# A change to a kernel

A Trainium2 kernel in raw Bass. Each change is traced through the code before it is run; then its result is given, and at the end why.

## The inputs

From the reference program:

~~~python
D_MODEL = 2048
BATCH = 1
SEQ = 256
DEPTH = 2
N_EVEN = (DEPTH + 1) // 2
N_ODD = DEPTH // 2
EPS = 1e-6
DA_WIDTH = D_MODEL // 2
DA_HEADS = 8
DA_HEAD_DIM = DA_WIDTH // DA_HEADS // 2
DA_V_DIM = 2 * DA_HEAD_DIM
ROPE_DIM = DA_HEAD_DIM // 4
ROPE_THETA = 500000.0
Q_BLOCK = 128
RW_WIDTH = D_MODEL // 2
RW_HEAD = 64
RW_HEADS = RW_WIDTH // RW_HEAD
DECAY_LORA = 64
AAA_LORA = 64
GATE_LORA = 32
RW_IN = 3 * RW_WIDTH + DECAY_LORA + AAA_LORA + GATE_LORA
RW_GN_EPS = 64e-5
EVEN_IN = 3 * DA_WIDTH + RW_IN
EVEN_OUT = DA_WIDTH + RW_WIDTH
HG_EXPAND = 128
HG_HEADS = D_MODEL // HG_EXPAND
HG_HEAD_DIM = D_MODEL // HG_HEADS
HG_CHUNK = 64
ODD_IN = 4 * D_MODEL
FFN_HIDDEN = -(-8 * D_MODEL // (3 * 256)) * 256
kernel_name = "hybrid_diffattn_rwkv7_hgrn2_swiglu"
_drawn_inputs = setup_inputs
def setup_inputs(seed: int = 0) -> dict:
    key = jax.random.key(seed)
    ks = iter(list(jax.random.split(key, 32)))
    nrm = lambda shape, scale: jax.random.normal(next(ks), shape, jnp.float32) * scale
    gain = lambda shape: 1.0 + nrm(shape, 0.02)
    D = D_MODEL
    return {
        "x": nrm((BATCH, SEQ, D), 1.0),
        "attn_norm_g": gain((DEPTH, D)),
        "ffn_norm_g": gain((DEPTH, D)),
        "final_norm_g": gain((D,)),
        "even_w_in": nrm((N_EVEN, D, EVEN_IN), D ** -0.5),
        "even_w_out": nrm((N_EVEN, EVEN_OUT, D), EVEN_OUT ** -0.5),
        "da_lambda": nrm((N_EVEN, 4, DA_HEAD_DIM), 0.1),
        "da_subln_g": gain((N_EVEN, DA_V_DIM)),
        "rw_mu": jax.random.uniform(next(ks), (N_EVEN, RW_IN), jnp.float32),
        "rw_w0": jax.random.uniform(next(ks), (N_EVEN, RW_WIDTH), jnp.float32, minval=-6.5, maxval=-1.5),
        "rw_w_up": nrm((N_EVEN, DECAY_LORA, RW_WIDTH), 0.1 * DECAY_LORA ** -0.5),
        "rw_a0": nrm((N_EVEN, RW_WIDTH), 0.1),
        "rw_a_up": nrm((N_EVEN, AAA_LORA, RW_WIDTH), 0.5 * AAA_LORA ** -0.5),
        "rw_g_up": nrm((N_EVEN, GATE_LORA, RW_WIDTH), GATE_LORA ** -0.5),
        "rw_k_k": 0.85 + nrm((N_EVEN, RW_WIDTH), 0.02),
        "rw_k_a": gain((N_EVEN, RW_WIDTH)),
        "rw_r_k": nrm((N_EVEN, RW_HEADS, RW_HEAD), 0.1),
        "rw_ln_w": gain((N_EVEN, RW_WIDTH)),
        "rw_ln_b": nrm((N_EVEN, RW_WIDTH), 0.01),
        "odd_w_in": nrm((N_ODD, D, ODD_IN), D ** -0.5),
        "odd_w_out": nrm((N_ODD, D, D), D ** -0.5),
        "hg_lower_bound": nrm((DEPTH, D), 1.0),
        "hg_norm_g": gain((N_ODD, HG_HEAD_DIM)),
        "ffn_w_gate": nrm((DEPTH, D, FFN_HIDDEN), D ** -0.5),
        "ffn_w_up": nrm((DEPTH, D, FFN_HIDDEN), D ** -0.5),
        "ffn_w_down": nrm((DEPTH, FFN_HIDDEN, D), FFN_HIDDEN ** -0.5),
    }
def setup_inputs(seed=0):
    import zlib
    import numpy as np
    out = dict(_drawn_inputs(seed))
    spreads = {}
    factors = {'ffn_norm_g': 2.744,
     'final_norm_g': 2.94,
     'da_subln_g': 3.776,
     'rw_w_up': 8.0,
     'rw_a0': 2.874,
     'rw_k_k': 7.378,
     'rw_k_a': 5.749,
     'rw_ln_w': 6.233,
     'rw_ln_b': 8.0,
     'hg_norm_g': 7.559}
    for name, (base, spread) in spreads.items():
        noise = np.random.default_rng([zlib.crc32(name.encode()), seed]).standard_normal(out[name].shape)
        drawn = base * np.exp(spread * noise) if base else spread * noise
        out[name] = __import__('jax').numpy.asarray(drawn.astype(out[name].dtype))
    for name, factor in factors.items():
        out[name] = (out[name] * factor).astype(out[name].dtype)
    return out
~~~

## The kernel

This version passes the check below. Parts that the changes do not touch are left out, as marked.

~~~python
from contextlib import ExitStack
import math
import numpy as np
import concourse.bass as bass
from concourse import mybir
F32 = mybir.dt.float32
F32R = mybir.dt.float32r
ACT = mybir.ActivationFunctionType
ALU = mybir.AluOpType
AX = mybir.AxisListType
P = 128
D = 2048
T = 256
KT = D // P
NRW = 8
NHG = 16
FB = 44
# ... lines 18 to 21 left out
HALF = KT // 2
LEVELS = 7
LAM_INIT = 0.8 - 0.6 * math.exp(0.0)
NEG_EXP_HALF = -math.exp(-0.5)
LOG_SHIFT = 24
C_ONES, C_HEAD, C_ROT = 0, 128, 256
# ... lines 28 to 38 stand in the diff
G_LB0, G_LB1 = 80, 96
G_SUB, G_HGN, G_MUW, G_MUG = 112, 113, 114, 115
G_LAM = 116
NG = G_LAM + 256
def shape_constants():
    c = np.zeros((P, C_END), np.float32)
    i = np.arange(P)
    c[:, C_ID:C_ID + P] = np.eye(P)
# ... lines 47 to 52 left out
    s, t = i[:, None], i[None, :]
    for l in range(LEVELS):
# ... lines 55 to 62 stand in the diff
    ang = (np.arange(T, dtype=np.float32)[None, :] * inv[:, None]).astype(np.float32)
    c[:, C_COS:C_COS + T] = 1.0
    for comp in range(2):
        for half in range(2):
            r = 64 * comp + 8 * half
            c[r:r + 8, C_COS:C_COS + T] = np.cos(ang)
            c[r:r + 8, C_SIN:C_SIN + T] = np.sin(ang)
    low = np.where(i[None, :] <= i[:, None], 0.0, -1e30)
    c[:, C_CAUSAL:C_CAUSAL + P] = low
    c[:, C_CAUSAL + 2 * P:C_CAUSAL + 3 * P] = low
    return c
def build(nc, xT, w_even, w_even_out, w_odd, w_odd_out, w_gu, w_down, consts, gains, par, par_ln, wa_up, g_up, out):
    with ExitStack() as ctx:
# ... lines 76 to 83 left out
        ms = sb("mix_split", [P, KT, 2, T], F32R)
        hh, hl = hs[:, :, 0], hs[:, :, 1]
        mh, ml = ms[:, :, 0], ms[:, :, 1]
        cst = sb("constants_sb", [P, C_END])
        gn = sb("gains_sb", [P, NG])
# ... lines 89 to 95 stand in the diff
            n = int(np.prod(shape))
            ap = arena[:, used[0]:used[0] + n]
            used[0] += n
            assert used[0] <= ARENA, used[0]
            if len(shape) == 2:
                ap = ap.rearrange("p (a b) -> p a b", b=shape[1])
            if len(shape) == 3:
                ap = ap.rearrange("p (a b c) -> p a b c", b=shape[1], c=shape[2])
            return ap
        def flat(ap):
            return ap.rearrange("p a b -> p (a b)")
        def bc(ap, n):
            return ap.unsqueeze(1).broadcast_to([P, n, ap.shape[1]])
# ... lines 109 to 115 left out
        e2 = take(2, P)
        AR = take(2, 2, P)
# ... lines 118 to 128 stand in the diff
        S0 = take(P)
        yc = take(4, 64)
# ... lines 131 to 133 left out
        otmp = take(T)
# ... lines 135 to 144 left out
        prob = take(2, 3 * P)
# ... lines 146 to 149 left out
        atmp = take(T)
# ... lines 151 to 173 left out
        used[0] = ARENA - 5 * T
        nsq = take(4, T)
        nss = take(T)
        ident = cst[:, C_ID:C_ID + P]
        ones = cst[:, C_ONES:C_ONES + P]
        head_ones = cst[:, C_HEAD:C_HEAD + P]
# ... lines 180 to 185 stand in the diff
        omka = small[:, 12:13]
        nbm = small[:, 13:15]
# ... lines 188 to 202 left out
        pm = ctx.enter_context(nc.psum_tensor("mixer_banks", [P, 6 * 512], F32))
        def bank(b, n=1):
            return pm[:, b * 512:(b + n) * 512]
# ... lines 206 to 211 left out
        S = {}
        for group in (
            "consts_in gains_in x_in0 x_in1 x_in2 x_in3 credits sq sq_sum sq_total norm_ln norm_rstd h32 h_high h_low out_done",
            "lam_dve lam_act",
            "dve_once low_mixed low_acts even_scaled",
# ... lines 217 to 227 stand in the diff
            for name in group.split():
                S[name] = sem(name)
# ... lines 230 to 232 left out
        class Block:
            def __init__(self, base, i=None, step=0, kt=KT):
                self.kt = kt
# ... lines 236 to 238 left out
            def load(self, sp, src):
                sp.wait_ge(low_done, 2 * self.n + 2)
                sp.dma_start(raw[:, self.raw, 0:self.kt], src).then_inc(landed[self.raw], 16)
            def high(self, act, half):
                ks = slice(half * HALF, half * HALF + HALF)
                act.wait_ge(landed[self.raw], self.loads * 16)
                act.wait_ge(half_done, 2 * self.n + half + 1)
                act.activation(wh[:, self.res, ks], raw[:, self.raw, ks], ACT.Copy).then_inc(high_done, 1)
            def low(self, dve, half):
                ks = slice(half * HALF, half * HALF + HALF)
                dve.wait_ge(high_done, 2 * self.n + half + 1)
                dve.tensor_tensor(wl[:, self.res, ks], raw[:, self.raw, ks],
                                  wh[:, self.res, ks].bitcast(F32), ALU.subtract).then_inc(low_done, 1)
            def tile(self, pe, k, split, incs=(1, 1)):
                if k % HALF == 0:
                    pe.wait_ge(low_done, 2 * self.n + k // HALF + 1 + 2 * RAW)
                if k == 0:
                    pe.wait_ge(evac_done, self.n + 1)
                stop = k == self.kt - 1
                pe.matmul(acc[self.acc][:, 0:2 * T], wh[:, self.res, k], flat(split[:, k]), start=k == 0, stop=stop)
                last = pe.matmul(acc[self.acc][:, 0:T], wl[:, self.res, k], split[:, k, 0], start=False, stop=stop,
                                 skip_group_check=True)
                if k % HALF == HALF - 1 or k == self.kt - 1:
                    if incs[k // HALF]:
                        last.then_inc(half_done, incs[k // HALF])
            def run(self, pe, ks, split):
                half = ks[0] // HALF
                begins = ks[0] % HALF == 0
                if begins:
                    pe.wait_ge(high_done, 2 * self.n + half + 1)
                if ks[0] == 0:
                    pe.wait_ge(evac_done, self.n + 1)
                for k in ks:
                    pe.matmul(acc[self.acc][:, 0:2 * T], wh[:, self.res, k], flat(split[:, k]), start=k == 0, stop=k == self.kt - 1)
                if begins:
                    pe.wait_ge(low_done, 2 * self.n + half + 1 + 2 * RAW)
                for k in ks:
                    last = pe.matmul(acc[self.acc][:, 0:T], wl[:, self.res, k], split[:, k, 0], start=False, stop=k == self.kt - 1,
                                     skip_group_check=True)
                if ks[-1] % HALF == HALF - 1 or ks[-1] == self.kt - 1:
                    last.then_inc(half_done, 1)
            def products(self, pe, half, split):
                self.run(pe, range(half * HALF, min(self.kt, half * HALF + HALF)), split)
# ... lines 282 to 289 left out
        LOWRANK = 0
        EVEN = 2
        EVEN_OUT = EVEN + 6 * NRW
        FFN = []
        n = EVEN_OUT + KT
        for layer in range(2):
            at = []
# ... lines 297 to 300 left out
            if layer == 0:
                ODD = n
                ODD_OUT = ODD + 4 * NHG
                n = ODD_OUT + KT
        TOTAL = n
        def even_block(j, i=None):
            return lambda u: Block(EVEN + 6 * j + 6 + u, i, 12)
# ... lines 308 to 311 left out
        def _(sp):
# ... lines 313 to 321 left out
            sp.dma_start(cst[:, C_HEAD:], consts[:, C_HEAD:]).then_inc(S["consts_in"], 16)
# ... lines 323 to 333 left out
            def ffn(layer):
                first = 0
# ... lines 336 to 356 left out
        def _(pool):
# ... lines 358 to 360 left out
            def add_squares(m, rounds):
                pool.memset(nss, 0.0).then_inc(S["sq_sum"], 1)
                with pool.Fori(0, rounds) as i:
                    for u in range(4):
                        pool.wait_ge(S["sq"], m * KT + 4 * i + u + 1)
                        pool.wait_ge(S["sq_sum"], m * (KT + 1) + 4 * i + u + 1)
                        pool.tensor_tensor(nss, nss, nsq[:, u], ALU.add).then_inc(S["sq_sum"], 1)
            def even_step(j, more=True):
                def scale_next(u):
                    if more or u < 0:
                        scale(EVEN + 6 * j + 6 + u, even_dst[u], "even_scaled")
                scale_next(-1)
                pool.wait_ge(S["even_scaled"], 6 * j + 7)
                pool.wait_ge(S["at_end"], j + 1)
# ... lines 375 to 387 stand in the diff
                pool.wait_ge(S["norm_rstd"], 2 + 2 * layer)
                first = FB * layer
                for m, (gate_up, down) in zip(PASSES, FFN[layer]):
                    with pool.Fori(0, m // 2) as i:
                        for b in range(2):
                            scale(Block(gate_up + 2 * b, i, 4).n, gate32[:, b], "gate_scaled")
                            pool.wait_ge(S["hid_silu"], first + 2 * i + b + 1)
                            pool.tensor_tensor(sil[:, b], sil[:, b], nrs, ALU.mult).then_inc(S["hid_scaled"], 1)
                    first += m
# ... lines 397 to 408 left out
            waits(pool, NRW + 1, "rw_end", "at_end")
# ... lines 410 to 422 left out
        def _(act):
# ... lines 424 to 428 left out
            def high_part(k, gain):
                act.activation(hh[:, k], x[:, k], ACT.Copy, scale=gain).then_inc(S["h_high"], 1)
# ... lines 431 to 456 left out
            act.activation(thw[64:128], xm[64:128, 0], ACT.Copy).then_inc(S["low_acts"], 1)
# ... lines 458 to 461 left out
            def even_step(j, block, more=True):
# ... lines 463 to 485 left out
                act.activation(flat(Vn), bank(4)[:, 256:512], ACT.Copy).then_inc(S["rw_vn"], 1)
                high(5)
                if more:
# ... lines 489 to 499 stand in the diff
                    for c in range(2):
                        n = 2 * q + c
                        act.activation(prob[:, c, cols], prob[:, c, cols], ACT.Exp, bias=anb[:, n:n + 1], scale=0.125,
# ... lines 503 to 506 left out
                act.activation(flat(avn), bank(4)[:, 0:256], ACT.Copy).then_inc(S["at_vn"], 1)
                act.wait_ge(S["at_wT"], j + 1)
                act.activation(wt, bank(3)[:, 0:384], ACT.Copy).then_inc(S["at_wt"], 1)
# ... lines 510 to 519 left out
                act.activation(ars, aln, ACT.Exp, scale=-0.5, bias=c_ln08).then_inc(S["at_rs"], 1)
                high(11)
                z_copy(5)
                act.wait_ge(S["rw_kbT"], j + 1)
                act.activation(flat(kbn), bank(5)[:, 0:256], ACT.Copy).then_inc(S["rw_kbn"], 1)
                high(12)
                z_copy(6)
                act.wait_ge(S["rw_R0"], j + 1)
                act.activation(nR[:, 0], bank(5)[:, 256:384], ACT.Copy, scale=-1.0).then_inc(S["rw_nR0"], 1)
                act.wait_ge(S["rw_U0"], j + 1)
                act.activation(Us[:, 0], bank(5)[:, 384:512], ACT.Copy).then_inc(S["rw_Us0"], 1)
                act.wait_ge(S["rw_R1"], j + 1)
                act.activation(nR[:, 1], bank(1)[:, 0:P], ACT.Copy, scale=-1.0).then_inc(S["rw_nR1"], 1)
                act.wait_ge(S["rw_U1"], j + 1)
                act.activation(Us[:, 1], bank(2)[:, 0:P], ACT.Copy).then_inc(S["rw_Us1"], 1)
# ... lines 535 to 545 left out
                if more:
                    waits(act, j + 1, "rw_yTs", "rw_g")
# ... lines 548 to 558 left out
            def square(base, norm=None, gain=None):
                at_end = base + KT == TOTAL
# ... lines 561 to 575 left out
            def ffn(layer, gain):
                norm(1 + 2 * layer)
                first = 0
# ... lines 579 to 644 left out
        def _(dve):
# ... lines 646 to 672 left out
            l4 = gn[:, G_LAM:G_LAM + 256].rearrange("p (a b c) -> p a b c", a=2, b=2)
# ... lines 674 to 693 left out
            def even_step(j, block, more=True):
# ... lines 695 to 707 left out
                dve.wait_ge(S["rw_end"], j + 1)
                dve.wait_ge(S["rw_par"], 32 * j + 32)
                dve.tensor_scalar(omka, pj[:, P_KA:P_KA + 1], -1.0, 1.0, ALU.mult, ALU.add).then_inc(S["rw_prep"], 1)
                dve.tensor_tensor(d3, r3[:, :, 0:T], r3[:, :, 1:], ALU.subtract).then_inc(S["rw_prep"], 1)
                dve.wait_ge(S["rw_prep"], 9 * j + 2)
                for c, name in ((1, "rw_xk"), (0, "rw_xr"), (2, "rw_xv")):
                    dve.scalar_tensor_tensor(xm[:, c], d3[:, c], pj[:, P_MU + c:P_MU + c + 1], r3[:, c, 1:],
                                             ALU.mult, ALU.add).then_inc(S[name], 1)
# ... lines 716 to 720 left out
                for c in range(2):
                    dve.tensor_tensor_scan(b_sum[:, c, 1:], ones, lw[:, c * P:(c + 1) * P], 0.0, ALU.mult, ALU.add).then_inc(S["rw_b"], 1)
# ... lines 723 to 731 left out
                dve.tensor_scalar(d3[:, 0], ag, pj[:, P_KA:P_KA + 1], omka, ALU.mult, ALU.add).then_inc(S["rw_t1"], 1)
# ... lines 733 to 739 left out
                dve.tensor_tensor(bk[:, 1], d3[:, 0], flat(e2), ALU.mult).then_inc(S["rw_kt"], 1)
                dve.wait_ge(S["rw_e1"], 2 * j + 2)
                dve.tensor_tensor(AR[:, :, 1], xm[:, 0].rearrange("p (c t) -> p c t", c=2), e1[:, :, 1:], ALU.mult).then_inc(S["rw_rt"], 1)
                waits(dve, j + 1, "rw_rn", "rw_kk")
                dve.tensor_tensor(otmp, rn, rn, ALU.mult).then_inc(S["rw_prep"], 1)
                dve.wait_ge(S["rw_prep"], 9 * j + 5)
                dve.scalar_tensor_tensor(otmp, otmp, -0.5, d3[:, 2], ALU.mult, ALU.mult).then_inc(S["rw_prep"], 1)
                dve.wait_ge(S["rw_prep"], 9 * j + 6)
                dve.scalar_tensor_tensor(otmp, otmp, 1.5, rn, ALU.add, ALU.mult).then_inc(S["rw_prep"], 1)
                dve.wait_ge(S["rw_prep"], 9 * j + 7)
                dve.tensor_tensor(d3[:, 1], d3[:, 1], otmp, ALU.mult).then_inc(S["rw_prep"], 1)
                dve.wait_ge(S["rw_prep"], 9 * j + 8)
                dve.tensor_tensor(AR[:, :, 0], d3[:, 1].rearrange("p (c t) -> p c t", c=2), e1[:, :, 0:P], ALU.mult).then_inc(S["rw_at"], 1)
                dve.tensor_tensor(d3[:, 2], d3[:, 1], ag, ALU.mult).then_inc(S["rw_prep"], 1)
                dve.wait_ge(S["rw_prep"], 9 * j + 9)
                dve.tensor_tensor(bk[:, 0], d3[:, 2], flat(e2), ALU.mult).then_inc(S["rw_bt"], 1)
# ... lines 756 to 759 left out
                dve.tensor_tensor(aro, bank(3).rearrange("p (a b) -> p a b", a=2), bc(cst[:, C_SIN:C_SIN + T], 2), ALU.mult).then_inc(S["at_sin"], 1)
                dve.wait_ge(S["at_sin"], j + 1)
                dve.wait_ge(S["at_cos"], 2 * j + 2)
                dve.tensor_tensor(qk, qk, aro, ALU.add).then_inc(S["at_qk"], 1)
# ... lines 764 to 781 stand in the diff
                def level(l):
# ... lines 783 to 796 stand in the diff
                dve.wait_ge(S["at_mx"], 2 * j + 2)
                dve.tensor_scalar(anb, amx, -0.125, None, ALU.mult).then_inc(S["at_nb"], 1)
# ... lines 799 to 808 left out
                for q, cols in ((0, slice(0, P)), (1, slice(P, 3 * P))):
                    dve.tensor_scalar(wq[:, cols], prob[:, 1, cols], asum[:, 2 * q + 1:2 * q + 2], None, ALU.mult).then_inc(S["at_w0"], 1)
                dve.wait_ge(S["at_w0"], 2 * j + 2)
                for q, cols in ((0, slice(0, P)), (1, slice(P, 3 * P))):
                    dve.scalar_tensor_tensor(wq[:, cols], prob[:, 0, cols], asum[:, 2 * q:2 * q + 1], wq[:, cols], ALU.mult, ALU.add).then_inc(S["at_w"], 1)
# ... lines 814 to 818 left out
                dve.wait_ge(S["at_rs"], j + 1)
                dve.tensor_tensor(on, bank(3)[:, 0:256].rearrange("p (a b) -> p a b", a=2),
                                  ars.unsqueeze(2).broadcast_to([P, 2, P]), ALU.mult).then_inc(S["at_on"], 1)
                level(4)
                evacuate(3)
# ... lines 824 to 832 stand in the diff
                level(6)
                waits(dve, j + 1, "rw_S", "rw_scl")
                dve.scalar_tensor_tensor(S0, bank(1)[:, P:2 * P], scl, head_ones, ALU.mult, ALU.mult).then_inc(S["rw_S0"], 1)
# ... lines 836 to 841 left out
                dve.tensor_tensor(yc, y4, ymean.unsqueeze(2).broadcast_to([P, 4, 64]), ALU.subtract).then_inc(S["rw_yc"], 1)
# ... lines 843 to 847 left out
                dve.tensor_tensor(yc, yc, yrs.unsqueeze(2).broadcast_to([P, 4, 64]), ALU.mult).then_inc(S["rw_yn"], 1)
                evacuate(4)
                low(13)
                waits(dve, j + 1, "rw_yTs", "rw_bv")
# ... lines 852 to 860 stand in the diff
            dve.wait_ge(S["consts_in"], 16)
            for u in range(5):
# ... lines 863 to 865 left out
            even_step(0, even_block(0))
            with dve.Fori(0, 3) as i:
                for e in range(2):
                    even_step(1 + 2 * i + e, even_block(1 + e, i))
            even_step(7, even_block(7), more=False)
            added = [0]
            def square(base, kt=KT, norm=None, gain=None):
                def one(k, u, this, ahead):
# ... lines 874 to 876 left out
                    dve.tensor_tensor(x[:, k], x[:, k], a, ALU.add).then_inc(half_added, 1)
                    dve.wait_ge(half_added, k + 1 + first)
                    dve.tensor_tensor(x[:, k], x[:, k], b, ALU.add).then_inc(evac_done, 1)
# ... lines 880 to 884 left out
                first = added[0]
                added[0] += KT
                at_end = base + KT == TOTAL
# ... lines 888 to 892 left out
            def ffn(layer, gain):
                first = FB * layer
                for m, (gate_up, down) in zip(PASSES, FFN[layer]):
                    with dve.Fori(0, m // 2) as i:
                        for b in range(2):
# ... lines 898 to 908 left out
                            dve.tensor_scalar(mh[:, 2 * i + b], hid32[:, b], 1.0, None, ALU.mult).then_inc(S["hid_high"], 1)
                            dve.wait_ge(S["hid_high"], n + 1)
                            dve.tensor_tensor(ml[:, 2 * i + b], hid32[:, b], mh[:, 2 * i + b].bitcast(F32), ALU.subtract).then_inc(S["hid_done"], 1)
# ... lines 912 to 918 left out
            dve.tensor_tensor(base_mask, base_mask, level_mask(0), ALU.add).then_inc(S["dve_once"], 1)
# ... lines 920 to 1019 left out
        def _(pe):
            def norm(m):
                first = (LOWRANK, FFN[0][0][0], ODD, FFN[1][0][0], None)[m]
# ... lines 1023 to 1040 left out
            def even_step(j, block, more=True):
                done = [0]
                def dense(n):
                    for part in range(done[0] // HALF, (done[0] + n - 1) // HALF + 1):
                        ks = range(max(done[0], part * HALF) % KT, (min(done[0] + n, part * HALF + HALF) - 1) % KT + 1)
# ... lines 1046 to 1050 left out
                pe.wait_ge(S["at_end"], j + 1)
# ... lines 1052 to 1056 left out
                pe.matmul(bank(3), rot, flat(aqk), start=True, stop=True).then_inc(S["at_rot"], 1)
                dense(8)
                pe.wait_ge(S["rw_sq"], j + 1)
                pe.matmul(bank(2)[:, 0:T], head_ones, d3[:, 2], start=True, stop=True).then_inc(S["rw_ss"], 1)
                pe.wait_ge(S["rw_xv"], j + 1)
                for c in range(2):
                    last = transposed(bank(4)[:, 256 + c * P:256 + (c + 1) * P], xm[:, 2, c * P:(c + 1) * P])
                last.then_inc(S["rw_vt"], 1)
# ... lines 1065 to 1079 stand in the diff
                    rows, cols = slice(64 * h, 64 * h + 64), slice(c * P, (c + 1) * P)
                    last = pe.matmul(bank(2 + n // 2)[:, (n % 2) * 256:(n % 2) * 256 + 256], bk[rows, 1, cols],
# ... lines 1082 to 1088 stand in the diff
                    pe.matmul(bank(4 + c)[:, 0:P], qk[rows, 0, 0:P], qk[rows, 1, 0:P], start=True, stop=True)
# ... lines 1090 to 1109 stand in the diff
                dense(3)
# ... lines 1111 to 1114 left out
                pe.wait_ge(S["at_sm"], 2 * j + 2)
# ... lines 1116 to 1136 left out
                pe.wait_ge(S["at_on"], j + 1)
                for q in range(2):
                    last = transposed(bank(4)[:, q * P:(q + 1) * P], on[:, q])
                last.then_inc(S["at_oT"], 1)
# ... lines 1141 to 1144 left out
                transposed(bank(5)[:, 0:P], bk[:, 1, 0:P])
                transposed(bank(5)[:, P:2 * P], bk[:, 0, 0:P]).then_inc(S["rw_kbT"], 1)
                dense(4)
                z(6)
                pe.wait_ge(S["rw_kbn"], j + 1)
                for h in range(2):
                    last = pe.matmul(bank(5)[:, 256 + 64 * h:320 + 64 * h], KTR[:, 2 * h, 0:P], Vn[:, 0, 64 * h:64 * h + 64], start=True, stop=True)
                last.then_inc(S["rw_R0"], 1)
                dense(3)
                txt(6)
                dense(4)
# ... lines 1156 to 1162 stand in the diff
                pe.matmul(bank(1)[:, P:2 * P], kbn[:, 0], Vn[:, 0], start=True, stop=False)
                pe.matmul(bank(1)[:, P:2 * P], kbn[:, 1], Us[:, 0], start=False, stop=True).then_inc(S["rw_S"], 1)
# ... lines 1165 to 1171 stand in the diff
                for h in range(2):
                    last = pe.matmul(bank(1)[:, 64 * h:64 * h + 64], KTR[:, 2 * h + 1, 0:P], Vn[:, 1, 64 * h:64 * h + 64],
                                     start=False, stop=True, skip_group_check=True)
                last.then_inc(S["rw_R1"], 1)
# ... lines 1176 to 1182 stand in the diff
                pe.matmul(bank(2)[:, 384:512], AR[:, 1, 1], S0, start=True, stop=False, skip_group_check=True)
# ... lines 1184 to 1190 stand in the diff
                pe.matmul(bank(1)[:, 0:T], gu[0:32], sgl[0:32], start=True, stop=True).then_inc(S["rw_g"], 1)
                dense(KT * 6 - done[0])
                pe.wait_ge(S["rw_yn"], j + 1)
                for c in range(2):
                    last = transposed(bank(1)[:, 256 + c * P:256 + (c + 1) * P], flat(yc)[:, c * P:(c + 1) * P])
# ... lines 1196 to 1204 stand in the diff
                    for n in range(base + skip, base + 4):
                        for half in range(2):
                            Block(n, kt=kt).products(pe, half, split)
                    return
                with pe.Fori(0, rounds) as i:
                    for u in range(4):
                        for half in range(2):
                            Block(base + u, i, 4, kt=kt).products(pe, half, split)
            def ffn(layer):
                norm(1 + 2 * layer)
                first = FB * layer
                for m, (gate_up, down) in zip(PASSES, FFN[layer]):
                    if gate_up == FFN[layer][0][0]:
                        run(gate_up, 1, hs, skip=2)
# ... lines 1219 to 1227 stand in the diff
            norm(2)
            def odd_step(h, last=False):
                def dense(first, end):
# ... lines 1231 to 1242 stand in the diff
                    for c in range(2):
                        cols = slice(c * P, (c + 1) * P)
# ... lines 1245 to 1250 stand in the diff
                pe.matmul(bank(5)[:, 384:512], A01, In[:, 0], start=True, stop=False)
                pe.matmul(bank(5)[:, 384:512], AM[:, 0, P:T], In[:, 1], start=False, stop=True).then_inc(S["hg_o"], 1)
# ... lines 1253 to 1258 left out
            for n in range(2, 4):
                for half in range(2):
                    Block(ODD + n).products(pe, half, hs)
            with pe.Fori(0, NHG - 1) as h:
# ... lines 1263 to 1269 stand in the diff
           rw_w_up, rw_a0, rw_a_up, rw_g_up, rw_k_k, rw_k_a, rw_r_k, rw_ln_w, rw_ln_b, odd_w_in, odd_w_out,
           hg_lower_bound, hg_norm_g, ffn_w_gate, ffn_w_up, ffn_w_down):
    import concourse.bacc as bacc
    from concourse.bass_utils import run_bass_kernel_spmd as run
    a = np.asarray
# ... lines 1275 to 1280 left out
    lowrank = blocks(np.concatenate([we[:, 6144:6304], np.zeros((D, 96), np.float32)], 1))
    cols = [blocks(we[:, n * 1024:(n + 1) * 1024]) for n in range(6)]
    order = [cols[g][j] for j in range(NRW) for g in (3, 4, 5, 0, 1, 2)]
    w_even = np.concatenate([lowrank, np.stack(order)])
# ... lines 1285 to 1290 left out
    for at, v in ((G_ATT0, attn_norm_g[0]), (G_FFN0, ffn_norm_g[0]), (G_ATT1, attn_norm_g[1]), (G_FFN1, ffn_norm_g[1]),
                  (G_FIN, final_norm_g), (G_LB0, hg_lower_bound[0]), (G_LB1, hg_lower_bound[1]), (G_SUB, da_subln_g[0]),
                  (G_HGN, hg_norm_g[0]), (G_MUW, mu[3072:3200])):
# ... lines 1294 to 1314 left out
~~~

## The check

Each version is built for the chip and then run in the instruction-level simulator with its race detector on. The run must end, and the outputs must be finite and agree with the reference within bounds. A version can fail by a data race, a semaphore race, a deadlock, NaN or inf, wrong values, a read of memory that it has not written, or a refusal by the build. The simulator fills memory that was never written with NaN and refuses most reads of bytes that still belong to an earlier tile.

## Change 1, to the kernel above

~~~diff
--- before.py
+++ after.py
@@ -28,11 +28,13 @@
 C_LVL = 384
 C_ID = C_LVL + LEVELS * P
 C_TRI = C_ID + P
-C_LOW0 = C_TRI + 2 * P
-C_COS = C_LOW0 + P
+C_COS = C_TRI + 2 * P
 C_SIN = C_COS + T
 C_CAUSAL = C_SIN + T
-C_END = C_CAUSAL + 3 * P
+C_HALF = C_CAUSAL + 3 * P
+C_LOW0 = C_HALF + 6 * 64
+C_IDH = C_LOW0 + 64
+C_END = C_IDH + 64
 P_MU, P_W0, P_A0, P_KK, P_KA, P_RK = 0, 3, 4, 5, 6, 7
 NPAR = 8
 G_ATT0, G_FFN0, G_ATT1, G_FFN1, G_FIN = 0, 16, 32, 48, 64
@@ -55,8 +57,12 @@
         b = 1 << l
         m = (s // (2 * b) == t // (2 * b)) & ((s // b) % 2 == 0) & ((t // b) % 2 == 1)
         c[:, C_LVL + l * P:C_LVL + (l + 1) * P] = m
+        halves = lambda a: np.concatenate([a[:64, :64], a[64:, 64:]])
+        if l < 6:
+            c[:, C_HALF + 64 * l:C_HALF + 64 * (l + 1)] = halves(m)
         if l == 0:
-            c[:, C_LOW0:C_LOW0 + P] = m.T
+            c[:, C_LOW0:C_LOW0 + 64] = halves(m.T)
+            c[:, C_IDH:C_IDH + 64] = halves(np.eye(P))
     c[:, C_TRI:C_TRI + P] = s < t
     c[:, C_TRI + P:C_TRI + 2 * P] = s <= t
     inv = (1.0 / (np.float32(500000.0) ** (np.arange(0, 16, 2, dtype=np.float32) / np.float32(16)))).astype(np.float32)
@@ -89,7 +95,7 @@
         small = sb("small", [P, 96])
         x = sb("x_residual", [P, KT, T])[:]
         nrs = sb("norm_scale", [P, T])[:]
-        ARENA = 16785
+        ARENA = 16017
         arena = sb("arena", [P, ARENA])
         used = [0]
         def take(*shape):
@@ -118,11 +124,14 @@
         bk = take(2, T)
         rkb = take(T)
         Vn = take(2, P)
-        LTR = take(4, 2 * P)
+        RTR = take(4, P)
+        Ld = take(4, 64)
+        Lx = take(4, 64)
+        Tf = take(4, P)
         KTR = take(4, 2 * P)
-        TT = take(4, 2, P)
-        Xb = take(2, 4, P)
-        Zs = take(4, P)
+        TT = take(4, 2, 64)
+        Xb = take(2, 4, 64)
+        Zs = take(4, 64)
         nR = take(2, P)
         Us = take(2, P)
         kbn = take(2, P)
@@ -180,6 +189,9 @@
         rot = cst[:, C_ROT:C_ROT + P]
         def level_mask(l):
             return cst[:, C_LVL + l * P:C_LVL + (l + 1) * P]
+        def half_mask(l):
+            return cst[:, C_HALF + 64 * l:C_HALF + 64 * (l + 1)]
+        HALVES = (slice(0, 64), slice(64, P))
         c_eps, c_gn, c_ln08, c_shift = (small[:, i:i + 1] for i in range(4))
         nlam = small[:, 7:8]
         lamt = small[:, 8:12]
@@ -217,11 +229,11 @@
             "gate_scaled hid_silu hid_scaled hid_prod hid_high hid_done hg_scaled",
             "rw_par rw_late rw_xr rw_xk rw_xv rw_za rw_sig rw_a rw_b rw_mid rw_e1 rw_e2 rw_ebm rw_scl rw_sq rw_kk",
             "rw_ss rw_ssmax rw_ssln rw_rn rw_prep rw_t1 rw_at rw_bt rw_kt rw_rt rw_rk rw_bonus rw_bv rw_vt rw_vn",
-            "rw_m1 rw_m2 rw_m3 rw_LTR rw_KTR rw_T0 rw_TT rw_X rw_Z rw_Zs rw_TXT rw_kbT rw_kbn rw_R0 rw_nR0 rw_U0 rw_Us0",
+            "rw_m1 rw_m2 rw_m3 rw_RTR rw_L rw_KTR rw_T0 rw_TT rw_Tf rw_X rw_Z rw_Zs rw_TXT rw_kbT rw_kbn rw_R0 rw_nR0 rw_U0 rw_Us0",
             "rw_S rw_S0 rw_R1 rw_nR1 rw_U1 rw_Us1 rw_y rw_ymean rw_yc rw_ysq rw_yvar rw_yln rw_yrs rw_yn rw_yT rw_yTs",
-            "rw_sum rw_g rw_out rw_hi rw_end",
+            "rw_sum rw_g rw_out rw_end",
             "at_rot at_sin at_cos at_qk at_s at_sm at_mx at_nb at_p at_rc at_w0 at_w at_wT at_wt at_vT at_vn at_o at_ss at_ln",
-            "at_rs at_on at_oT at_out at_hi at_end",
+            "at_rs at_on at_oT at_out at_end",
             "hg_par hg_sig hg_silu hg_lf hg_k hg_b hg_D hg_E hg_X hg_mm hg_AM hg_AT hg_A01 hg_iT hg_In hg_o hg_ss",
             "hg_ln hg_rs hg_on hg_oT hg_out hg_hi hg_end",
         ):
@@ -375,13 +387,16 @@
                 for c in range(2):
                     pool.tensor_tensor(qk[:, c], aqk[:, c], cst[:, C_COS:C_COS + T], ALU.mult).then_inc(S["at_cos"], 1)
                 scale_next(0)
-                scale_next(1)
-                pool.wait_ge(S["rw_LTR"], 2 * j + 2)
-                for l in range(1, LEVELS):
+                pool.wait_ge(S["rw_L"], 2 * j + 2)
+                for l in range(1, LEVELS - 1):
                     pool.wait_ge(S["rw_Z"], 6 * j + max(l - 2, 0))
-                    pool.tensor_tensor(Xb[:, l % 2], LTR[:, :, 0:P], bc(level_mask(l), 4), ALU.mult).then_inc(S["rw_X"], 1)
-                    if l == 4:
-                        scale_next(2)
+                    pool.tensor_tensor(Xb[:, l % 2], Ld, bc(half_mask(l), 4), ALU.mult).then_inc(S["rw_X"], 1)
+                    if l in (2, 4):
+                        scale_next(l // 2)
+                pool.wait_ge(S["rw_TT"], 7 * j + 6)
+                pool.tensor_tensor(Tf.rearrange("p n (a b) -> p n a b", a=2), TT[:, :, 1].unsqueeze(2).broadcast_to([P, 4, 2, 64]),
+                                   head_ones.rearrange("p (a b) -> p a b", a=2).unsqueeze(1).broadcast_to([P, 4, 2, 64]),
+                                   ALU.mult).then_inc(S["rw_Tf"], 1)
                 scale_next(3)
                 scale_next(4)
             def ffn(layer):
@@ -489,11 +504,16 @@
                     waits(act, j + 1, "rw_rk", "rw_t1", "rw_kk", "rw_sq", "rw_a")
                     act.dma_start(wa, wa_up[j + 1]).then_inc(S["rw_par"], 16)
                     act.dma_start(pj, par[j + 1]).then_inc(S["rw_par"], 16)
+                act.wait_ge(S["rw_m1"], j + 1)
+                l4 = bank(0, 2).rearrange("p (n c) -> p n c", n=4)
+                act.activation(Ld, l4[:, :, 0:64], ACT.Copy).then_inc(S["rw_L"], 1)
+                act.activation(Lx[0:64], l4[0:64, :, 64:P], ACT.Copy).then_inc(S["rw_L"], 1)
                 high(6)
                 high(7)
                 def z_copy(l):
+                    rows = slice(0, P) if l < LEVELS - 1 else HALVES[1]
                     act.wait_ge(S["rw_Z"], 6 * j + l)
-                    act.activation(flat(Zs), bank(2), ACT.Copy).then_inc(S["rw_Zs"], 1)
+                    act.activation(flat(Zs)[rows], bank(2)[rows, 0:256], ACT.Copy).then_inc(S["rw_Zs"], 1)
                 z_copy(1)
                 act.wait_ge(S["at_nb"], j + 1)
                 for q, cols in enumerate((slice(0, P), slice(P, 3 * P))):
@@ -764,18 +784,17 @@
                 evacuate(0)
                 low(5)
                 tri = bc(cst[:, C_TRI:C_TRI + 2 * P], 2)
+                m4 = bank(0, 2).rearrange("p (n c) -> p n c", n=4)
                 dve.wait_ge(S["rw_m1"], j + 1)
-                for n in range(2):
-                    dve.tensor_tensor(LTR[:, 2 * n:2 * n + 2], bank(n).rearrange("p (a b) -> p a b", a=2), tri, ALU.mult).then_inc(S["rw_LTR"], 1)
+                dve.tensor_tensor(TT[:, :, 1], m4[:, :, 0:64], bc(half_mask(0), 4), ALU.mult).then_inc(S["rw_T0"], 1)
                 dve.wait_ge(S["rw_m3"], j + 1)
                 for h in range(2):
-                    dve.tensor_tensor(TT[:, 2 * h:2 * h + 2, 0], bank(5 - h)[:, 0:T].rearrange("p (a b) -> p a b", a=2),
-                                      bc(cst[:, C_LOW0:C_LOW0 + P], 2), ALU.mult).then_inc(S["rw_T0"], 1)
-                dve.wait_ge(S["rw_LTR"], 2 * j + 2)
-                dve.tensor_tensor(TT[:, :, 1], LTR[:, :, 0:P], bc(level_mask(0), 4), ALU.mult).then_inc(S["rw_T0"], 1)
+                    dve.tensor_tensor(TT[:, 2 * h:2 * h + 2, 0], bank(4 + h)[:, 0:P].rearrange("p (c k) -> p c k", c=2),
+                                      bc(cst[:, C_LOW0:C_LOW0 + 64], 2), ALU.mult).then_inc(S["rw_T0"], 1)
                 dve.wait_ge(S["rw_T0"], 3 * j + 3)
                 t8 = TT.rearrange("p a b c -> p (a b) c")
-                dve.tensor_tensor(t8, bc(ident, 8), t8, ALU.subtract).then_inc(S["rw_TT"], 1)
+                dve.tensor_tensor(t8, bc(cst[:, C_IDH:C_IDH + 64], 8), t8, ALU.subtract).then_inc(S["rw_TT"], 1)
+                dve.tensor_tensor(RTR, m4[:, :, P:2 * P], bc(cst[:, C_TRI + P:C_TRI + 2 * P], 4), ALU.mult).then_inc(S["rw_RTR"], 1)
                 dve.wait_ge(S["rw_m2"], j + 1)
                 for n in range(2):
                     dve.tensor_tensor(KTR[:, 2 * n:2 * n + 2], bank(2 + n).rearrange("p (a b) -> p a b", a=2), tri, ALU.mult).then_inc(S["rw_KTR"], 1)
@@ -783,14 +802,14 @@
                     dve.wait_ge(S["rw_TXT"], 6 * j + l)
                     if l < LEVELS - 1:
                         t = TT.rearrange("p a b c -> p (a b c)")
-                        dve.tensor_tensor(t, t, bank(0, 2), ALU.subtract).then_inc(S["rw_TT"], 1)
+                        dve.tensor_tensor(t, t, bank(0), ALU.subtract).then_inc(S["rw_TT"], 1)
                     else:
-                        t = TT[:, :, 1]
-                        dve.tensor_tensor(t, t, bank(0, 2).rearrange("p (a b c) -> p a b c", a=4, b=2)[:, :, 1], ALU.subtract).then_inc(S["rw_TT"], 1)
+                        dve.wait_ge(S["rw_Tf"], j + 1)
+                        dve.tensor_scalar(Tf[0:64, :, 64:P], bank(0)[0:64, 0:256].rearrange("p (n c) -> p n c", n=4), -1.0, None, ALU.mult).then_inc(S["rw_TT"], 1)
                 low(6)
                 dve.wait_ge(S["at_s"], j + 1)
                 for c in range(2):
-                    dve.tensor_tensor(prob[:, c], bank(4 + c)[:, 0:384], cst[:, C_CAUSAL:C_END], ALU.add).then_inc(S["at_sm"], 1)
+                    dve.tensor_tensor(prob[:, c], bank(4 + c)[:, 0:384], cst[:, C_CAUSAL:C_HALF], ALU.add).then_inc(S["at_sm"], 1)
                 dve.wait_ge(S["at_sm"], 2 * j + 2)
                 dve.reduce_max(amx[:, 0:2], prob[:, :, 0:P], AX.X).then_inc(S["at_mx"], 1)
                 dve.reduce_max(amx[:, 2:4], prob[:, :, P:3 * P], AX.X).then_inc(S["at_mx"], 1)
@@ -824,9 +843,9 @@
                 low(11)
                 dve.wait_ge(S["at_oT"], j + 1)
                 dve.tensor_scalar(atmp, bank(4)[:, 0:256], gn[:, G_SUB:G_SUB + 1], None, ALU.mult).then_inc(S["at_out"], 1)
-                dve.wait_ge(S["at_out"], j + 1)
-                dve.tensor_scalar(mh[:, j], atmp, 1.0, None, ALU.mult).then_inc(S["at_hi"], 1)
-                dve.wait_ge(S["at_hi"], j + 1)
+                dve.wait_ge(S["at_out"], 2 * j + 1)
+                dve.tensor_scalar(mh[:, j], atmp, 1.0, None, ALU.mult).then_inc(S["at_out"], 1)
+                dve.wait_ge(S["at_out"], 2 * j + 2)
                 dve.tensor_tensor(ml[:, j], atmp, mh[:, j].bitcast(F32), ALU.subtract).then_inc(S["at_end"], 1)
                 level(5)
                 low(12)
@@ -852,9 +871,9 @@
                 dve.tensor_tensor(yT, yT, rkb, ALU.add).then_inc(S["rw_sum"], 1)
                 waits(dve, j + 1, "rw_sum", "rw_g")
                 dve.tensor_tensor(otmp, yT, bank(1)[:, 0:T], ALU.mult).then_inc(S["rw_out"], 1)
-                dve.wait_ge(S["rw_out"], j + 1)
-                dve.tensor_scalar(mh[:, NRW + j], otmp, 1.0, None, ALU.mult).then_inc(S["rw_hi"], 1)
-                dve.wait_ge(S["rw_hi"], j + 1)
+                dve.wait_ge(S["rw_out"], 2 * j + 1)
+                dve.tensor_scalar(mh[:, NRW + j], otmp, 1.0, None, ALU.mult).then_inc(S["rw_out"], 1)
+                dve.wait_ge(S["rw_out"], 2 * j + 2)
                 dve.tensor_tensor(ml[:, NRW + j], otmp, mh[:, NRW + j].bitcast(F32), ALU.subtract).then_inc(S["rw_end"], 1)
             dve.wait_ge(S["lam_act"], 2)
             dve.tensor_scalar(homl, hlb, -1.0, 1.0, ALU.mult, ALU.add)
@@ -1065,15 +1084,24 @@
                 dense(24)
                 waits(pe, j + 1, "rw_at", "rw_bt", "rw_rt", "rw_kt", "rw_sig", "rw_a")
                 hc = [(h, c) for h in range(2) for c in range(2)]
-                for n, (h, c) in enumerate(hc):
-                    rows, cols = slice(64 * h, 64 * h + 64), slice(c * P, (c + 1) * P)
-                    last = pe.matmul(bank(n // 2)[:, (n % 2) * 256:(n % 2) * 256 + 256], bk[rows, 0, cols],
-                                     AR[rows, c].rearrange("p a b -> p (a b)"), start=True, stop=True)
+                for i in range(3):
+                    for c in range(2):
+                        for h in range(2):
+                            rows, o = HALVES[h], bank(h)[:, c * 256:c * 256 + 256]
+                            at = [slice(c * P + 64 * b, c * P + 64 * b + 64) for b in range(2)]
+                            if i == 0:
+                                pe.matmul(o[:, P:2 * P], bk[rows, 0, c * P:(c + 1) * P], AR[rows, c, 1], start=True, stop=True)
+                            elif i == 1:
+                                pe.matmul(o[0:64, 0:P], bk[rows, 0, at[0]], AR[rows, c, 0], start=True, stop=True)
+                            else:
+                                last = pe.matmul(o[64:P, 0:64], bk[rows, 0, at[1]], AR[rows, c, 0, 64:P], start=True, stop=True)
                 last.then_inc(S["rw_m1"], 1)
                 pe.wait_ge(S["rw_vn"], j + 1)
-                for n, (h, c) in enumerate(hc):
-                    rows, cols = slice(64 * h, 64 * h + 64), slice(c * P, (c + 1) * P)
-                    last = pe.matmul(bank(5 - h)[:, c * P:(c + 1) * P], AR[rows, c, 0], bk[rows, 0, cols], start=True, stop=True)
+                for b in range(2):
+                    for c in range(2):
+                        for h in range(2):
+                            rows, at = HALVES[h], slice(c * P + 64 * b, c * P + 64 * b + 64)
+                            last = pe.matmul(bank(4 + h)[HALVES[b], 64 * c:64 * c + 64], AR[rows, c, 0, HALVES[b]], bk[rows, 0, at], start=True, stop=True)
                 last.then_inc(S["rw_m3"], 1)
                 waits(pe, j + 1, "at_sin", "rw_ssmax")
                 for n, (h, c) in enumerate(hc):
@@ -1082,7 +1110,7 @@
                                      AR[rows, c].rearrange("p a b -> p (a b)"), start=True, stop=True)
                 last.then_inc(S["rw_m2"], 1)
                 dense(3)
-                pe.wait_ge(S["rw_T0"], 3 * j + 2)
+                pe.wait_ge(S["rw_T0"], 3 * j + 3)
                 waits(pe, j + 1, "at_qk")
                 for c in range(2):
                     rows = slice(64 * c, 64 * c + 64)
@@ -1090,20 +1118,35 @@
                     last = pe.matmul(bank(4 + c)[:, P:3 * P], qk[rows, 0, P:T], qk[rows, 1], start=True, stop=True)
                 last.then_inc(S["at_s"], 1)
                 def z(l):
-                    pe.wait_ge(S["rw_X"], 6 * j + l)
                     pe.wait_ge(S["rw_TT"], 7 * j + l)
+                    if l == LEVELS - 1:
+                        for n in range(4):
+                            last = pe.matmul(bank(2)[64:P, 64 * n:64 * n + 64], Lx[0:64, n], TT[0:64, n, 0], start=True, stop=True)
+                        last.then_inc(S["rw_Z"], 1)
+                        return
+                    pe.wait_ge(S["rw_X"], 5 * j + l)
                     if l == 1:
                         pe.wait_ge(S["rw_KTR"], 2 * j + 2)
                     for n in range(4):
-                        last = pe.matmul(bank(2)[:, n * P:(n + 1) * P], Xb[:, l % 2, n], TT[:, n, 0], start=True, stop=True)
+                        for r in HALVES:
+                            last = pe.matmul(bank(2)[r, 64 * n:64 * n + 64], Xb[r, l % 2, n], TT[r, n, 0], start=True, stop=True)
                     last.then_inc(S["rw_Z"], 1)
                 def txt(l):
                     pe.wait_ge(S["rw_Zs"], 6 * j + l)
+                    if l == LEVELS - 1:
+                        for n in range(4):
+                            last = pe.matmul(bank(0)[0:64, 64 * n:64 * n + 64], Zs[64:P, n], TT[64:P, n, 1], start=True, stop=True)
+                        last.then_inc(S["rw_TXT"], 1)
+                        return
+                    if l == 1:
+                        pe.wait_ge(S["rw_RTR"], j + 1)
+                        pe.wait_ge(S["rw_L"], 2 * j + 2)
                     for n in range(4):
-                        o = bank(0, 2)[:, n * 256:(n + 1) * 256]
-                        if l < LEVELS - 1:
-                            pe.matmul(o[:, 0:P], TT[:, n, 1], Zs[:, n], start=True, stop=True)
-                        last = pe.matmul(o[:, P:2 * P], Zs[:, n], TT[:, n, 1], start=True, stop=True)
+                        o = bank(0)[:, n * P:(n + 1) * P]
+                        for r in HALVES:
+                            pe.matmul(o[r, 0:64], TT[r, n, 1], Zs[r, n], start=True, stop=True)
+                        for r in HALVES:
+                            last = pe.matmul(o[r, 64:P], Zs[r, n], TT[r, n, 1], start=True, stop=True)
                     last.then_inc(S["rw_TXT"], 1)
                 dense(3)
                 z(1)
@@ -1156,7 +1199,7 @@
                 pe.wait_ge(S["rw_TT"], 7 * j + 7)
                 pe.wait_ge(S["rw_nR0"], j + 1)
                 for h in range(2):
-                    last = pe.matmul(bank(5)[:, 384 + 64 * h:448 + 64 * h], TT[:, 2 * h, 1], nR[:, 0, 64 * h:64 * h + 64], start=True, stop=True)
+                    last = pe.matmul(bank(5)[:, 384 + 64 * h:448 + 64 * h], Tf[:, 2 * h], nR[:, 0, 64 * h:64 * h + 64], start=True, stop=True)
                 last.then_inc(S["rw_U0"], 1)
                 dense(2)
                 pe.wait_ge(S["rw_Us0"], j + 1)
@@ -1165,7 +1208,7 @@
                 for h in range(2):
                     o, v = bank(2)[:, 256 + 64 * h:320 + 64 * h], slice(64 * h, 64 * h + 64)
                     pe.matmul(o, KTR[:, 2 * h, P:2 * P], Vn[:, 0, v], start=True, stop=False)
-                    pe.matmul(o, LTR[:, 2 * h, P:2 * P], Us[:, 0, v], start=False, stop=True)
+                    pe.matmul(o, RTR[:, 2 * h], Us[:, 0, v], start=False, stop=True)
                 dense(2)
                 pe.wait_ge(S["rw_S0"], j + 1)
                 pe.matmul(bank(1)[:, 0:P], AR[:, 1, 0], S0, start=True, stop=False, skip_group_check=True)
@@ -1176,7 +1219,7 @@
                 dense(2)
                 pe.wait_ge(S["rw_nR1"], j + 1)
                 for h in range(2):
-                    last = pe.matmul(bank(2)[:, 64 * h:64 * h + 64], TT[:, 2 * h + 1, 1], nR[:, 1, 64 * h:64 * h + 64], start=True, stop=True)
+                    last = pe.matmul(bank(2)[:, 64 * h:64 * h + 64], Tf[:, 2 * h + 1], nR[:, 1, 64 * h:64 * h + 64], start=True, stop=True)
                 last.then_inc(S["rw_U1"], 1)
                 dense(2)
                 pe.wait_ge(S["rw_Us1"], j + 1)
@@ -1184,7 +1227,7 @@
                 for h in range(2):
                     o, v = bank(2)[:, 384 + 64 * h:448 + 64 * h], slice(64 * h, 64 * h + 64)
                     pe.matmul(o, KTR[:, 2 * h + 1, P:2 * P], Vn[:, 1, v], start=False, stop=False, skip_group_check=True)
-                    last = pe.matmul(o, LTR[:, 2 * h + 1, P:2 * P], Us[:, 1, v], start=False, stop=True, skip_group_check=True)
+                    last = pe.matmul(o, RTR[:, 2 * h + 1], Us[:, 1, v], start=False, stop=True, skip_group_check=True)
                 last.then_inc(S["rw_y"], 1)
                 pe.matmul(bank(0)[:, 0:T], head_ones, rkb, start=True, stop=True).then_inc(S["rw_bonus"], 1)
                 pe.wait_ge(S["rw_late"], 32 * j + 32)
@@ -1196,9 +1239,8 @@
                 last.then_inc(S["rw_yT"], 1)
             pe.wait_ge(S["consts_in"], 16)
             even_step(0, even_block(0))
-            with pe.Fori(0, 3) as i:
-                for e in range(2):
-                    even_step(1 + 2 * i + e, even_block(1 + e, i))
+            for j in range(1, NRW - 1):
+                even_step(j, even_block(j))
             even_step(7, even_block(7), more=False)
             def run(base, rounds, split, kt=KT, skip=0):
                 if rounds == 1:
@@ -1219,9 +1261,13 @@
                         run(gate_up + 4, m // 2 - 1, hs)
                     else:
                         run(gate_up, m // 2, hs)
+                    pe.wait_ge(S["hid_done"], first + HALF)
+                    Block(down, kt=m).products(pe, 0, ms)
                     first += m
                     pe.wait_ge(S["hid_done"], first)
-                    run(down, KT // 4, ms, kt=m)
+                    Block(down, kt=m).products(pe, 1, ms)
+                    run(down, 1, ms, kt=m, skip=1)
+                    run(down + 4, KT // 4 - 1, ms, kt=m)
             waits(pe, NRW + 1, "rw_end", "at_end")
             run(EVEN_OUT, KT // 4, ms)
             ffn(0)
@@ -1231,12 +1277,16 @@
                     for part in range(first // HALF, 0 if last else (end - 1) // HALF + 1):
                         ks = range(max(first, part * HALF) % KT, (min(end, part * HALF + HALF) - 1) % KT + 1)
                         Block(ODD + 4 + part * HALF // KT, h, 4).run(pe, ks, hs)
+                def out_tiles(b, ks, incs):
+                    for k in ks if last else ():
+                        Block(ODD_OUT + b).tile(pe, k, ms, incs)
                 pe.wait_ge(S["hg_end"], h + 1)
                 pe.wait_ge(S["hg_scaled"], 4 * h + 2)
                 for c in range(2):
                     prod = transposed(bank(5)[:, c * P:(c + 1) * P], hi[:, c * P:(c + 1) * P])
                 prod.then_inc(S["hg_iT"], 1)
                 dense(0, 32)
+                out_tiles(0, range(KT - 1), (1, 2))
                 pe.wait_ge(S["hg_X"], 14 * h + 14)
                 pe.matmul(bank(4)[:, 0:P], XX[:, 6, 0:P], XX[:, 6, P:T], start=True, stop=True)
                 for l in range(6):
@@ -1245,6 +1295,7 @@
                         prod = pe.matmul(pm[:, l * T + c * P:l * T + (c + 1) * P], XX[:, l or 7, cols], XX[:, l, cols], start=True, stop=True)
                 prod.then_inc(S["hg_mm"], 1)
                 dense(32, 46)
+                out_tiles(1, range(KT - 1), (0, 1))
                 pe.wait_ge(S["hg_AT"], 3 * h + 3)
                 waits(pe, h + 1, "hg_A01", "hg_In")
                 pe.matmul(bank(5)[:, 256:384], AM[:, 0, 0:P], In[:, 0], start=True, stop=True)
@@ -1263,7 +1314,10 @@
                 odd_step(h)
             odd_step(NHG - 1, last=True)
             pe.wait_ge(S["hg_end"], NHG + 1)
-            run(ODD_OUT, KT // 4, ms)
+            Block(ODD_OUT).tile(pe, KT - 1, ms, (1, 2))
+            Block(ODD_OUT + 1).tile(pe, KT - 1, ms, (0, 1))
+            run(ODD_OUT, 1, ms, skip=2)
+            run(ODD_OUT + 4, KT // 4 - 1, ms)
             ffn(1)
             norm(4)
 def kernel(x, attn_norm_g, ffn_norm_g, final_norm_g, even_w_in, even_w_out, da_lambda, da_subln_g, rw_mu, rw_w0,
~~~

### Trace

1. Hunks in order.
- Constants: `C_HALF`, 64-wide `C_LOW0`, `C_IDH`; 384 more columns.
- `ARENA` 16785 to 16017; `LTR` becomes `RTR`, `Ld`, `Lx`, `Tf`; `TT`, `Xb`, `Zs` halve.
- Semaphores: `rw_LTR` becomes `rw_RTR`, `rw_L`; `rw_Tf` added; `rw_hi`, `at_hi` removed.
- Pool: `Xb` for levels 1..5, then `Tf`; `scale_next(1)` moves.
- ACT: copies banks 0-1 to `Ld`, `Lx`; `z_copy` narrows.
- DVE: reads banks 0-1 into `TT`, `RTR`; level 6 writes `Tf`; `at_out`, `rw_out` count twice.
- PE: `rw_m1`, `rw_m3`, `z`, `txt` in 64-blocks; even loop unrolled; first down block split; `out_tiles` in the last odd step.

2. Space. Old takes: 1024+1024+1024+512 = 3584 (`LTR`, `TT`, `Xb`, `Zs`). New: 512+256+256+512+512+512+256 = 2816. The drop of 768 equals 16785−16017. Constants add 384, so the net is 1536 bytes less.

3. Counts per step j. `rw_T0`: 1+2 = 3; PE now waits `3 * j + 3`, covering both readers of banks 4, 5 before the `at_s` matmuls. `rw_X`: levels 1..5, PE waits `5 * j + l`, reaching 40 at j=7, l=5. `rw_Z`, `rw_Zs`, `rw_TXT`: 6 each, the level-6 branches included. `rw_TT`: 1+6 = 7. `at_out`, `rw_out`: two increments, the second behind the wait on the first; j=0 waits 1, 2; j=7 waits 15, 16. `rw_L`: two ACT increments, waited only at `2 * j + 2`. All agree.

4. Who wrote what `Ld` copies? For bank(h), column base 256c: i=0 writes all rows, columns 128:256; i=1 rows 0:64, columns 0:128; i=2 rows 64:128, columns 0:64. `l4[:, :, 0:64]` is covered by i=1 and i=2, `l4[0:64, :, 64:P]` by i=1, `m4[:, :, P:2 * P]` by i=0. The unwritten block, rows 64:128 columns 64:128, is read by nobody. `rw_m3` writes bank(4+h) rows `HALVES[b]`, columns 0:128, exactly the range DVE reads. Each matmul is start and stop alone, so nothing accumulates.

5. Are ACT and DVE ordered on banks 0-1? ACT: `act.wait_ge(S["rw_m1"], j + 1)`, then the `Ld` and `Lx` copies from `bank(0, 2)`. DVE: `dve.wait_ge(S["rw_m1"], j + 1)`, then `TT[:, :, 1]` from `m4[:, :, 0:64]`, later `RTR` from `m4[:, :, P:2 * P]`. Before the change only DVE read these banks here. Both engines are released by the same increment. DVE's printed waits up to the `RTR` line are `rw_m1`, `rw_m3`, `rw_T0`; none comes from ACT. ACT waits on neither `rw_T0` nor `rw_RTR` before its copies. Both cover all four quadrants of banks 0 and 1, at j=0 already. The Trainium skill, page PSUM — Partial Sum Buffer, states that two engines on one bank and quadrant collide, ScalarE read against VectorE read included, at equal or disjoint columns. This is an unordered bank conflict on every step.

6. Do PE row tiles share a bank? In `z(l)`, r=0:64 reads SBUF rows 0:64 and writes bank(2) partitions 0:64; r=64:128 writes partitions 64:128. Row tiles differ, quadrants differ too. The same page reports the PE collision for one bank and quadrant, so these pairs are disjoint. `txt` pairs likewise. In `rw_m1` and `rw_m3` the row tile h picks the bank. `z(6)` (rows 0:64, output 64:128) follows z(5) through `rw_TT` 7j+6; `txt(6)` follows `rw_Zs` 6j+6. Closed.

7. Overwrite of bank 0 by `txt(1)`: readers are DVE `TT` (`rw_T0`, waited 3j+3), `RTR` and the ACT copies; `txt(1)` waits `rw_RTR` j+1 and `rw_L` 2j+2. Bank 1 is next written at `rw_S`, after those waits. Bank 2 in `z(1)` waits `rw_KTR`. Ordered.

8. `Lx` read in `z(6)`: PE passed `rw_L` 2j+2 in `txt(1)`. Next step's ACT writes of `Ld`, `Lx` wait `rw_m1` j+2, which PE issues after z(5), z(6); z(5) waited pool's last `Ld` read through `rw_X`. `Xb` slot reuse: l=3 waits `rw_Z` 6j+1, z(1) done; l=5 waits 6j+3.

9. `Tf`. Pool waits `rw_TT` 7j+6, reads `TT[:, :, 1]`, writes all 128 columns, zero off the diagonal blocks by `head_ones` (its definition is in lines left out). DVE level 6 waits `rw_Tf`, writes `Tf[0:64, :, 64:P]`, increments `rw_TT` to 7j+7, which PE waits before `rw_U0`. Next step's DVE write of `TT` comes after DVE passed `rw_Tf`. Pool's next `Tf` write follows `rw_TT`, behind the next `rw_m1`, behind PE's `rw_U1`. Pool operands are SBUF only.

10. Values at level 6. With A = TT0 rows 0:64 and B = TT1 rows 64:128: Z = Lxᵀ·A lands on partitions 64:128; Zᵀ·B = Aᵀ·Lx·B lands on 0:64, negated into the upper-right block. The old update subtracted from a zero block, giving the same. `Ld` is unmasked, but each half mask lies in s<t, so `tri` was redundant. Shapes match.

11. Down block split. PE waits `hid_done` first+8, runs half 0 over k=0..7, then waits first+m for half 1; `run(down, 1, skip=1)` and `run(down + 4, 3)` cover the other 15 blocks. `PASSES` is left out; m above 8 is needed and cannot be confirmed.

12. `out_tiles`. Let n = `ODD_OUT`. Block n: k=7 adds 1 (`half_done` 2n+1 relative), k=15 adds 2 later. Block n+1: k=7 adds 0, k=15 adds 1. Total 4, as before. Block n+1's high half 0 waits `2 * self.n + half + 1` with credits whose amount is left out; with two resident slots, and supposing 3 credits, it would need real count 2n for half 0 and 2n+1 for half 1, both met before block n ends. The count reaches 2n+3 when block n finishes, at which point block n+1 k=0..14 are issued earlier on PE. k=0..14 read `ms` tiles behind `hg_end` h+1; k=15 waits `NHG + 1`. The loader and `high`/`low` ordering on ACT and DVE lies in lines left out, so a deadlock is neither shown nor excluded. An increment of 2 skipping 2n+2 meets one wait by one increment.

13. Operands: matmul outputs start at partition 0 or 64, `lhsT` and `rhs` share their start; DVE takes one PSUM input per instruction; SBUF inputs start at 0. Legal.

14. Weighing. Counts, coverage, overwrites and values close. The one fault the printed lines show is step 5: the new ACT copies to `Ld`, `Lx` and DVE's reads for `TT`, `RTR` hit banks 0-1 with no semaphore between them, met at j=0, long before the uncertain `out_tiles` schedule of step 12. It is a read against a read, and whether the detector counts that the Trainium skill does not say, which leaves real room for a pass. The forecast is a PSUM bank conflict reported as a data race.

Verdict before the run: it fails with a data race (chance of passing: 42 in 100).

### Result

The version failed with a data race.

~~~text
PsumBankConflict: PSUM bank conflict (core 0): DVE READ(mixer_banks) and the earlier Activation READ(mixer_banks) both use PSUM bank 2, partitions 0-31, and nothing orders them: the earlier instruction is Activation instruction #68 and engine DVE is only synchronized with Activation instructions through #64.
Prior Instruction I-1946 : ACT Activation out=[dt.float32@arena_set+5895:[[16017, 64], [1, 256]]] in=[dt.float32@mixer_banks_set+64:[[3072, 64], [256, 4], [1, 64]], 0, 1, 0] func=ActivationFunctionType.Copy  update:S[rw_L]++1
Current Instruction I-4281 : DVE TensorTensor wait:S[rw_m1]>=1 out=[dt.float32@arena_set+7751:[[16017, 128], [128, 4], [1, 64]]] in=[dt.float32@mixer_banks_set:[[3072, 128], [256, 4], [1, 64]], dt.float32@constants_sb_set+2560:[[3072, 128], [0, 4], [1, 64]]] op=AluOpType.mult  update:S[rw_T0]++1
~~~

## Trying a fix

Step 5 found it. Activation #68, `I-1946`, is the `Lx` copy; DVE `I-4281` is the `TT` product, synchronized only through #64. A wait on `rw_L` for 2j+2 before that product orders it, and the later `RTR` read, behind both copies.

~~~diff
--- before.py
+++ after.py
@@ -787,4 +787,5 @@
                 m4 = bank(0, 2).rearrange("p (n c) -> p n c", n=4)
                 dve.wait_ge(S["rw_m1"], j + 1)
+                dve.wait_ge(S["rw_L"], 2 * j + 2)
                 dve.tensor_tensor(TT[:, :, 1], m4[:, :, 0:64], bc(half_mask(0), 4), ALU.mult).then_inc(S["rw_T0"], 1)
                 dve.wait_ge(S["rw_m3"], j + 1)
~~~

Two ACT increments per step make 2j+2 the count after the `Lx` copy, so both DVE reads of banks 0-1 follow it. The copies themselves wait on `rw_m1`, which precedes the DVE work held back, and the message shows ACT reaching them at j=0, so a new deadlock is unlikely. The larger risk is a fault hidden so far, above all the `out_tiles` order against ACT and DVE lines left out. Chance of passing: 80 in 100.

The patched version passed the check.

The run confirms the one added wait and shows no further fault; the patched version was not run on a chip. The patch cures the fault. It gives up the overlap of ACT's copies with DVE's first product. It also holds back the two `TT` products from banks 4 and 5, which need no such order; moving the wait and first product below them would spare that. The `out_tiles` forecast rested on left-out lines.

## Why change 1 failed

The rule that decides the case comes from the Trainium skill, page PSUM — Partial Sum Buffer: two engines may not use one bank and quadrant at once, even when both only read and the columns are disjoint.

Before the change only DVE read these banks here, so the rule between two engines did not touch these reads.

By that page a chip would be harmed too when the reads overlap, with status 1004 and mostly wrong read data (not run).

The trace in hindsight. Step 5 decided it, with the real cause. Its list of DVE's printed waits is complete only from the `rw_m1` wait on, and none of the three listed waits comes from ACT. Taken as all printed waits up to the `RTR` line it is false: `low(5)`, just above, waits on `high_done`, which ACT increments. ACT's `high(5)` precedes the copies, so that wait does not cover them and the finding stands. The numbers of steps 2 and 3 recount correctly.

The message settles step 14's doubt: the detector counts a read against a read.

Step 12 guessed "3 credits". Steps 7, 9, 11 and 12 rested in part on left-out lines. The patched version keeps `out_tiles`, the down split, `Tf` and the 64-blocks of `z` and `txt`, and it passed, so the deadlock that step 12 left open did not occur. No run tested any of these hunks alone.

Step 6 omitted that its page also quotes AWS barring different row tiles from one bank at once. The patched version keeps those pairs, and how they behave on the chip is not run.

To carry over. When a change gives a PSUM bank a second evacuating engine, check that a semaphore orders ScalarE against VectorE on each shared bank and quadrant. A common wait on the matmul does not order them, even for two reads of disjoint columns.
